# A change to a kernel

A Trainium2 kernel in raw Bass. Each change is traced through the code before it is run; then its result is given, and at the end why.

## The inputs

From the reference program:

~~~python
D_MODEL = 1024
BATCH = 1
SEQ = 256
DEPTH = 1
D_MIX = D_MODEL
D_CONV = D_MIX // 2
D_RET = D_MIX - D_CONV
N_RET_HEADS = 4
RET_HEAD_DIM = D_RET // N_RET_HEADS
CONV_WIDTH = 31
CHUNK = 128
D_FF = ((8 * D_MODEL // 3 + 255) // 256) * 256
D_PLE = 256
ROPE_BASE = 10000.0
EPS = 1e-6
D_IN = 2 * D_CONV + 4 * D_RET
DEPTH_2 = 2
GRID_W = 64
CTX_LEN = 256
N_MIXERS = 2
HEAD_DIM = 64
DA_HEADS = D_MODEL // (2 * HEAD_DIM)
NA_HEADS = D_MODEL // HEAD_DIM
NA_WIN_ROWS = 8
NA_WIN_COLS = 16
D_FF_2 = ((8 * D_MODEL + 3 * 256 - 1) // (3 * 256)) * 256
ROPE_THETA = 10000.0
Q_BLOCK = 128
_drawn_inputs = setup_inputs
def setup_inputs(seed=0):
    out = dict(first_inputs(seed))
    for name, value in second_inputs(seed + 1).items():
        if name != "x":
            out[name + "_2"] = value
    return out
def setup_inputs(seed=0):
    import zlib
    import numpy as np
    out = dict(_drawn_inputs(seed))
    spreads = {}
    factors = {'mix_pre_norm': 4.377,
     'conv_dw_b': 4.599,
     'conv_ln_w': 8.0,
     'conv_ln_b': 8.0,
     'mix_post_norm': 7.416,
     'ffn_pre_norm': 7.502,
     'ffn_post_norm': 8.0,
     'ple_post_norm': 8.0,
     'ada_b_2': 4.408,
     'norm_mix_2': 8.0,
     'norm_ffn_2': 5.067,
     'da_lambda_q1_2': 7.526,
     'da_lambda_k1_2': 8.0,
     'da_subln_2': 8.0,
     'na_rpb_2': 200.0,
     'norm_final_2': 23.274}
    for name, (base, spread) in spreads.items():
        noise = np.random.default_rng([zlib.crc32(name.encode()), seed]).standard_normal(out[name].shape)
        drawn = base * np.exp(spread * noise) if base else spread * noise
        out[name] = __import__('jax').numpy.asarray(drawn.astype(out[name].dtype))
    for name, factor in factors.items():
        out[name] = (out[name] * factor).astype(out[name].dtype)
    return out
~~~

## The kernel

This version passes the check below. Parts that the changes do not touch are left out, as marked.

~~~python
from contextlib import ExitStack
import numpy as np
import concourse.bass as bass
from concourse import mybir
F32 = mybir.dt.float32
F32R = mybir.dt.float32r
BF16 = mybir.dt.bfloat16
ALU = mybir.AluOpType
ACT = mybir.ActivationFunctionType
AX_X = mybir.AxisListType.X
P = 128
D = 1024
KT = D // P
SEQ = 256
NT = 2 * SEQ
# ... lines 16 to 19 left out
SLOTS = 4
# ... lines 21 to 24 left out
NA_H = 16
# ... lines 26 to 30 left out
class Phase:
    def __init__(self, name, step0, steps, pair0):
        self.name, self.step0, self.steps, self.pair0 = name, step0, steps, pair0
        self.per_pair = 3 if name.startswith("dn") else 1
        self.body = 1 if name == "pp" else 2 * self.per_pair
        self.iters = steps // self.body
        self.pairs = 0 if name == "pp" else steps // self.per_pair
def plan():
    out, step, pair = {}, 0, 0
    for name, steps in PHASES:
        out[name] = ph = Phase(name, step, steps, pair)
        step += steps
        pair += ph.pairs
    return out, step
PH, STEPS = plan()
UNITS = 2 * STEPS
PP0 = 2 * PH["pp"].step0
PP_ROW = 2 * PH["pg"].step0 - 2
PP_BANKS = (0, 1, 0, 7)
Q0, QP0 = 2 * PH["q0"].step0, PH["q0"].pair0
CHUNKS, CHUNK = 4, 6
WOVEN = CHUNK * (CHUNKS - 1)
ATT0 = 3 * DA_H
def chunk_unit(n):
    j, m, half = n // CHUNK, n % CHUNK // 2, n % 2
# ... lines 56 to 61 stand in the diff
NORMS = ["pre1", "c0", "post1", "fpre1", "fpost1", "ple1", "m0", "f0", "m1", "f1", "final"]
PCOLS = [("mix_pre", KT), ("mix_post", KT), ("ffn_pre", KT), ("ffn_post", KT), ("ple_post", KT), ("final", KT),
         ("n_mix", 2 * KT), ("n_ffn", 2 * KT), ("ada_b", 96), ("conv_w", CONV_T * CONV_W), ("conv_b", CONV_T),
         ("ln_w", CONV_T), ("ln_b", CONV_T), ("subln", 1), ("lam", 256)]
PAT = {}
_at = 0
# ... lines 68 to 82 left out
def section(l, part):
    return KT * ([0, 1, 4, 2, 3, 5][part] if l == 0 else part)
# ... lines 85 to 97 left out
def build(nc, wall, wada, cond, xin, pin, par, tab, tab_ret, tab_rope, tab_mask, rpb, out):
    with ExitStack() as ctx:
        sems = {}
        def S(name):
            if name not in sems:
                sems[name] = ctx.enter_context(nc.semaphore(name))
            return sems[name]
# ... lines 105 to 110 left out
        def at(name, shape, offset, dt=F32):
            size = 4 * int(np.prod(shape[1:]))
            assert offset + size <= base + arena_bytes, (name, offset + size - base - arena_bytes)
            return nc.alloc_sbuf_tensor_at(name, shape, dt, offset=offset)
# ... lines 115 to 118 left out
        class Region:
            def __init__(self, offset, size):
                self.o, self.end = offset, offset + size
            def take(self, name, shape, dt=F32):
                o = self.o
                self.o = (o + 4 * int(np.prod(shape[1:])) + 31) // 32 * 32
                assert self.o <= self.end, (name, self.o - self.end)
                return at(name, shape, o, dt)
        h = sb("h", [P, KT, NT])
        xs_at = cursor[0]
        xh = sb("xh", [P, KT, NT], F32R)
        xl = sb("xl", [P, KT, NT], F32R)
        y = sb("y", [P, KT, NT])
        y_at = cursor[0] - 4 * KT * NT
        raw = sb("raw", [P, SLOTS, HALF, 256])
        wh = sb("wh", [P, SLOTS, HALF, 256], F32R)
        wl = sb("wl", [P, SLOTS, HALF, 256], F32R)
# ... lines 136 to 140 left out
        mod = sb("mod", [P, 2, 48, 2])
        gsc = sb("gsc", [P, 2, 2, KT, 2])
        lam4 = sb("lam4", [P, 8])
        eps = sb("eps", [P, 1])
        idle = sb("idle", [P, 1])
        big_at = cursor[0]
        BIG = 4 * FT * NT * 2
        assert big_at + BIG <= base + arena_bytes, big_at + BIG - base - arena_bytes
# ... lines 149 to 154 stand in the diff
        sil = at("sil", [P, 2, NT], y_at)
        ft = at("ft", [P, 2, NT], y_at + 8 * NT)
        r = Region(big_at, BIG)
        u = r.take("u", [P, 16, SEQ])
        vb = r.take("vb", [P, 2, 512])
        up = r.take("up", [P, CONV_T, CONV_W - 1 + SEQ])
        cy = r.take("cy", [P, CONV_T, SEQ])
        sw = r.take("sw", [P, 8, SEQ])
        st = r.take("st", [P, RET_H, 384])
        on = r.take("on", [P, 2, RET_H, P])
        dt_ = r.take("dt_", [P, RET_H, 384])
        rcs = r.take("rcs", [P, 2, SEQ])
        ssq = r.take("ssq", [P, 8])
        csb = at("csb", [P, 2, D], big_at + BIG - 8 * D)
        ada = at("ada", [P, ADA_SLOTS, D], big_at + BIG - 8 * D - 4 * D * ADA_SLOTS)
        ada_late = at("ada_late", [P, 2, D], y_at + 8 * D)
        spare = (prm_at + 4 * PAT["lam"][0] + 31) // 32 * 32
        unread = nc.alloc_sbuf_tensor_at("unread", [P, D], BF16, offset=spare)
        assert r.o <= big_at + BIG - 8 * D - 4 * D * ADA_SLOTS and spare + 2 * D <= base + arena_bytes
        mix = at("mix", [P, KT, SEQ], y_at)
        r = Region(big_at + 8 * FT * SEQ, BIG - 8 * FT * SEQ - 4 * D * (ADA_SLOTS + 2))
        ptf = r.take("ptf", [P, 2, SEQ])
# ... lines 177 to 195 left out
        q1 = r.take("q1", [P, KT, SEQ])
        k1 = r.take("k1", [P, KT, NT])
        v1 = r.take("v1", [P, 4, D])
        bias = r.take("bias", [P, 2, NA_H, SEQ])
# ... lines 200 to 206 left out
        ps = ctx.enter_context(nc.psum_tensor("ps", [P, 8, 512], F32))
        landed = [S(f"landed{k}") for k in range(SLOTS)]
        hi_ready, lo_ready = S("hi_ready"), S("lo_ready")
# ... lines 210 to 212 left out
        bank_free = S("bank_free")
        def sums(name):
            return rstd_ps if name == "c0" else sums_ps
        def pair_banks(j, n, wide=False):
            if n == SEQ and wide:
                return ps[:, 2 * j:2 * j + 2, 0:SEQ]
            if n == SEQ:
                return ps[:, j, :].rearrange("p (a b) -> p a b", a=2)
            return ps[:, 2 * j:2 * j + 2, :]
        def tile_bank(j, o, n, wide=False):
# ... lines 223 to 227 left out
        rstd_ps, sums_ps, acc_ps = ps[:, 4, :], ps[:, 7, 0:NT // P], ps[:, 7, SEQ:NT]
# ... lines 229 to 233 left out
        def run(eng, ph, body, peel=0):
# ... lines 235 to 241 left out
        def pair_done(eng, ph, i, pair):
            eng.wait_ge(units_done, i * (2 * ph.body) + (2 * ph.step0 + 2 * ph.per_pair * (pair + 1) + SLOTS))
        def steps(eng, iters, per, depth, step):
# ... lines 245 to 260 left out
        class Link:
# ... lines 262 to 267 left out
            def steps(self, iters, per, depth, links, step):
# ... lines 269 to 280 left out
        def _(sp):
            def load(u_, slot, at_=None):
                sp.wait_ge(lo_ready, u_ + 1)
                sp.dma_start(raw[:, slot, :, :], wall[u_ if at_ is None else at_, :, :, :]).then_inc(landed[slot], 16)
            def swap_halves(j):
                sp.wait_ge(bank_free, QP0 + 3 * j + 2 + 2)
                for b in range(4):
                    src, dst = slice(32 * b, 32 * b + 32), slice(32 * (b ^ 1), 32 * (b ^ 1) + 32)
                    for m in range(2):
                        sp.dma_start(sww[dst, m, 2 * j:2 * j + 2, :], qk[src, m, 2 * j:2 * j + 2, 0:SEQ]).then_inc(S("swap_in"), 16)
            def load_ada(name, i, s, moved=0):
                per, slots, a0, _ = ADA_WOVEN[name]
                n = 2 * per
                if s < slots and last_tenant(name, s) is not None:
                    sp.wait_ge(ada_used, last_tenant(name, s) + 1 + ADA_SLOTS)
                sp.wait_ge(ada_used, i * n + (a0 + s + 1 + ADA_SLOTS - slots))
                if name == "gu0" and s == 0:
                    sp.wait_ge(S("xl_ready"), XL_COUNT["f0"])
                row = ada_row(i * n + a0 + s) if isinstance(i, int) else i * n + (a0 + s + moved)
                sp.dma_start(ada_slot(name, s % slots), wada[row, :, :]).then_inc(ada_landed[s % slots], 16)
            def load_bias(t, rr, kr):
                src = bass.AP(rpb.tensor, (kr + 7 - 2 * t - rr) * 31 + 15 - 63, [[1, 64], [15 * 31, NA_H], [1, 64]])
                sp.dma_start(bias[64 * rr:64 * rr + 64, t, :, 64 * kr:64 * kr + 64], src).then_inc(S("bias_in"), 16)
# ... lines 304 to 340 left out
            sp.dma_start(h[:, :, 0:SEQ], xin[:, :, 0:SEQ]).then_inc(S("x_in"), 16)
            sp.dma_start(csb[:], bass.AP(cond.tensor, 0, [[0, P], [D, 2], [1, D]])).then_inc(S("cond_in"), 16)
            for s in range(2):
                load(s, s)
            sp.dma_start(prm[:], par).then_inc(S("prm_in"), 16)
            sp.dma_start(ident[:], tab).then_inc(S("tab_in"), 16)
# ... lines 347 to 350 left out
            for u_ in range(2, 2 * PH["in_u"].steps):
                load(u_, u_ % SLOTS)
                if u_ >= 2:
                    load_ada("in_u", 0, u_ - 2)
            sp.dma_start(h[:, :, SEQ:NT], xin[:, :, SEQ:NT]).then_inc(S("ctx_in"), 16)
            at_ = 2 * PH["in_u"].steps
            for name in list(ADA_WOVEN)[1:]:
                if name == "gu0":
                    stream(at_, Q0)
                    for n in range(CHUNKS * CHUNK):
                        if n % CHUNK == 4 and n >= 10:
                            swap_halves((n - 10) // CHUNK)
                        load(Q0 + n, (Q0 + n) % SLOTS, chunk_unit(n))
                    at_ = Q0 + CHUNKS * CHUNK
                    for u_ in range(at_, at_ + 8):
                        if u_ == at_ + 4:
                            swap_halves(CHUNKS - 1)
                        load(u_, u_ % SLOTS)
                    at_ += 8
                if at_ < 2 * PH[name].step0:
                    stream(at_, 2 * PH[name].step0)
                at_ = 2 * (PH[name].step0 + PH[name].steps)
                stream(2 * PH[name].step0, at_, name)
            bias_unit = 2 * PH["q1"].step0 + SLOTS
# ... lines 375 to 381 stand in the diff
            stream(bias_unit + 16, UNITS)
            for k in range(0, KT, 4):
                sp.wait_ge(S("final_ready"), k + 4)
                sp.dma_start(out[:, k:k + 4, :], y[:, k:k + 4, 0:SEQ]).then_inc(S("stored"), 16)
            sp.wait_ge(S("stored"), 32)
        @block.gpsimd
        def _(pool):
            def low(u_, slot):
                pool.wait_ge(hi_ready, u_ + 1)
                nc.gpsimd.tensor_tensor(wl[:, slot, :, :], raw[:, slot, :, :], wh[:, slot, :, :].bitcast(F32),
                                        ALU.subtract).then_inc(lo_ready, 1)
            pool.sem_inc(lo_ready, SLOTS)
            nc.gpsimd.memset(eps[:], EPS).then_inc(S("consts"), 1)
            nc.gpsimd.memset(ones[:], 1.0).then_inc(S("consts"), 1)
            def lows(u0, u1):
                with pool.Fori(0, (u1 - u0) // SLOTS) as i:
                    for s in range(SLOTS):
                        low(i * SLOTS + (u0 + s), (u0 + s) % SLOTS)
                for u_ in range(u0 + (u1 - u0) // SLOTS * SLOTS, u1):
                    low(u_, u_ % SLOTS)
            ends = [Q0 + CHUNK, 2 * PH["wo1"].step0]
            first = 2 * PH["out"].step0
# ... lines 404 to 406 left out
            for part, tiles in enumerate((slice(0, 4), slice(4, 6))):
# ... lines 408 to 413 left out
                nc.gpsimd.tensor_tensor(at_u, at_u, sw[:, tiles, :], ALU.add).then_inc(S("ret_roped"), 1)
            def input_lows(src, xh0):
                for k in range(KT):
                    pool.wait_ge(S("xh_ready"), xh0 + k + 1)
                    nc.gpsimd.tensor_tensor(xl[:, k, 0:SEQ], src[:, k, 0:SEQ], xh[:, k, 0:SEQ].bitcast(F32), ALU.subtract)\
                        .then_inc(S("xl_ready"), 1)
# ... lines 420 to 425 left out
            def rotate(head):
                hh, hd = head % 2, head
                pool.wait_ge(bank_free, QP0 + 3 * (head // 2) + 2 + 2)
# ... lines 429 to 445 left out
                nc.gpsimd.tensor_tensor(qkl[:, hh, :, 0:SEQ], qkr[:, hh, :, 0:SEQ], qkh[:, hh, :, 0:SEQ].bitcast(F32),
                                        ALU.subtract).then_inc(S("qkr_ready"), 1)
            pool.wait_ge(S("rope_in"), 16)
            for j in range(CHUNKS):
                for head in (2 * j, 2 * j + 1):
                    u_ = Q0 + CHUNK * (j + 1) + head % 2
# ... lines 452 to 457 left out
            pool.wait_ge(bank_free, PH["v1"].pair0 + 2)
# ... lines 459 to 472 left out
        def _(act):
            def high(u_, n, slot):
                act.wait_ge(landed[slot], n * 16)
                act.wait_ge(units_done, u_ + 1)
                nc.scalar.activation(wh[:, slot, :, :], raw[:, slot, :, :], ACT.Copy).then_inc(hi_ready, 1)
            def high_step(ph, i, j):
                for half in range(2):
                    c = 2 * (ph.step0 + j + 1) + half
                    if isinstance(i, int) and c + 2 * ph.body * i >= UNITS:
                        return
                    high(i * (2 * ph.body) + c, i * (2 * ph.body // SLOTS) + (c // SLOTS + 1), c % SLOTS)
            def second_step(ph):
                for half in range(2):
                    u_ = 2 * (ph.step0 + 1) + half
# ... lines 487 to 498 left out
            def root(name, n, t0=0):
                act.wait_ge(S("sum_ready"), NORMS.index(name) + 1)
                nc.scalar.activation(rcol[:, t0 // P:n // P], sums(name)[:, t0 // P:n // P], ACT.Sqrt, scale=1.0 / D,
                                     bias=eps[:, 0:1]).then_inc(S("root_ready"), 1)
            def square_pair(ph, name, n, p, src=None):
# ... lines 504 to 510 left out
                elif n == NT and p == 3:
                    for o in range(2):
                        if o == 0:
                            act.wait_ge(S("tile_ready"), 1 + (name == "m1"))
                        else:
                            act.wait_ge(bank_free, ph.pair0 + p + 3)
                        nc.scalar.activation(new[:, o, :], src[:, 2 * p + o, 0:n], ACT.Square).then_inc(S("sq_new"), 1)
                    return
                else:
                    act.wait_ge(bank_free, ph.pair0 + p + 3)
                    src = src[:, 2 * p:2 * p + 2, 0:n]
                nc.scalar.activation(new, src, ACT.Square).then_inc(S("sq_new"), 2)
            def stream_summed(ph, name, n, src=None):
# ... lines 524 to 536 left out
                for u_ in ahead[1:]:
                    high(u_, u_ // SLOTS + 1, u_ % SLOTS)
            def norm(name, src, n, h_count=None, t0=0):
                preload(ACT.Sqrt)
                for k in range(KT):
                    if h_count is not None:
# ... lines 543 to 545 left out
            def split(sem, count0, src, n, scale=None, between=None):
                for k in range(KT):
                    if between and k in between:
                        between[k](k // 2)
                    act.wait_ge(S(sem), count0 + k + 1)
                    nc.scalar.activation(xh[:, k, 0:n], src[:, k, 0:n], ACT.Copy,
                                         scale=1.0 if scale is None else scale[:, k:k + 1]).then_inc(S("xh_ready"), 1)
            def split_shifted(count0, l, shift, n):
                for k in range(KT):
                    act.wait_ge(S("xr_ready"), count0 + k + 1)
                    for c in range(n // SEQ):
# ... lines 557 to 562 stand in the diff
                nc.scalar.activation(sq[:, k, 0:SEQ], h[:, k, 0:SEQ], ACT.Square).then_inc(S("sq_ready"), 1)
            act.wait_ge(S("cond_in"), 16)
            nc.scalar.activation(csb[:], csb[:], ACT.Silu).then_inc(S("cond_ready"), 1)
            act.wait_ge(S("consts"), 2)
            preload(ACT.Sqrt)
            root("pre1", SEQ)
            for u_ in range(2):
                high(u_, 1, u_)
            split("xr_ready", 0, y, SEQ, par_ap("mix_pre"))
# ... lines 572 to 577 left out
            def take(ph, i, j, dst, src, func):
                pair_done(act, ph, i, j)
                act.wait_ge(bank_free, i * 2 + (ph.pair0 + j + 2))
                settled(act)
                nc.scalar.activation(dst, src, func).then_inc(bank_free, 1)
            for j in range(2):
                high_step(PH["in_u"], 0, j)
# ... lines 585 to 589 left out
            def take_qkg(i):
                gate = isinstance(i, int)
                if gate:
                    act.wait_ge(bank_free, PH["in_f"].pair0 + 4 + 2)
# ... lines 594 to 619 left out
            nc.scalar.activation(ssq[:], ssq[:], ACT.Sqrt, scale=1.0 / P, bias=eps[:, 0:1]).then_inc(S("ret_root"), 1)
# ... lines 621 to 625 left out
            for c in range(CONV_T):
                nc.scalar.activation(mix[:, c, :], cy[:, c, :], ACT.Silu, scale=par_ap("ln_w", c, 1),
                                     bias=par_ap("ln_b", c, 1)).then_inc(S("mix_conv"), 1)
                act.wait_ge(S("mix_conv"), c + 1)
                nc.scalar.activation(xh[:, c, 0:SEQ], mix[:, c, :], ACT.Copy).then_inc(S("xh_ready"), 1)
            act.wait_ge(S("mix_ret"), 1)
            for c in range(CONV_T, KT):
                nc.scalar.activation(xh[:, c, 0:SEQ], mix[:, c, :], ACT.Copy).then_inc(S("xh_ready"), 1)
# ... lines 634 to 637 left out
            def take_pp(pair):
                if pair < 3:
                    act.wait_ge(S("pp_ready"), pair + 1)
                else:
                    act.wait_ge(units_done, PP0 + 2 + SLOTS)
# ... lines 643 to 650 left out
            def gate_up(ph, n, f0):
                def body(i, ahead=0):
                    for j in range(2):
# ... lines 654 to 658 left out
                        act.wait_ge(bank_free, i * 2 + (ph.pair0 + j + 3))
# ... lines 660 to 669 left out
            stream_summed(PH["dn"], "fpost1", SEQ)
            second_step(PH["pg"])
            split("h_ready", KT, h, SEQ)
            ph = PH["pg"]
            preload(ACT.Sigmoid)
            for p in range(4):
                if p:
                    high_step(ph, 0, p)
# ... lines 678 to 683 stand in the diff
            act.dma_start(rope[:], tab_rope).then_inc(S("rope_in"), 16)
# ... lines 685 to 697 stand in the diff
                    def exps(w):
                        q, k3, r6, b = w % 2, w % 3, w % 6, 4 - 4 * set_of(w)
                        act.wait_ge(S("s_max"), w + 1)
                        if w >= 2:
                            act.wait_ge(S("pt_psum"), w - 1)
                        for m in range(2):
                            for t in range(1 if k3 < 2 else 2):
                                c = slice(0, 512) if k3 < 2 else slice(t * 256, t * 256 + 256)
                                nc.scalar.activation(e2[:, q, m, c], ps[:, b + m, c], ACT.Exp, scale=0.125,
                                                     bias=sm[:, r6, 2 * t + m:2 * t + m + 1],
# ... lines 708 to 724 left out
                    for w in range(WOVEN):
# ... lines 726 to 730 left out
                        u_ = Q0 + CHUNK + 2 + w
# ... lines 732 to 744 left out
                    nc.scalar.activation(ort[:], ort[:], ACT.Sqrt, scale=1.0 / P, bias=eps[:, 0:1]).then_inc(S("da_root"), 1)
                    for t in range(4):
                        for b in range(2):
                            act.wait_ge(S("o_t"), 2 * t + b + 1)
                            nc.scalar.activation(xh[:, 4 * b:4 * b + 4, t * P:t * P + P],
                                                 ps[:, b + 2 * (t % 2), :].rearrange("p (a b) -> p a b", a=4), ACT.Copy,
                                                 scale=par_ap("subln")).then_inc(S("oh_ready"), 1)
                else:
# ... lines 753 to 758 left out
                    def step(i, w):
# ... lines 760 to 764 left out
                        if live(i, w, KT // 2, 4):
# ... lines 766 to 768 left out
                            for m in range(2):
                                nc.scalar.activation(e1[:, q, m, :], ps[:, 2 * q + m, :], ACT.Exp, bias=sm1[:, w, 2 + m:3 + m],
                                                     accum_out=sm1[:, w, 4 + m:5 + m]).then_inc(S("ne_ready"), 1)
                    steps(act, KT // 2, 4, 2, step)
                    for t in range(2):
                        for b in range(2):
                            act.wait_ge(S("no_t"), 2 * t + b + 1)
                            nc.scalar.activation(xh[:, 4 * b:4 * b + 4, t * P:t * P + P].rearrange("p a (r c) -> p a r c", c=64),
                                                 ps[:, b + 2 * t, :].rearrange("p (a r c) -> p a r c", a=4, c=64)[:, :, :, ::-1],
                                                 ACT.Copy)\
# ... lines 779 to 785 stand in the diff
                stream_summed(PH[f"dn{l}"], ("m1", "final")[l], n, h)
        @block.tensor
        def _(pe):
            def unit_ready(ph, i, j, half):
                c = 2 * (ph.step0 + j) + half
                pe.wait_ge(lo_ready, i * (2 * ph.body) + (c + 1 + SLOTS))
                return c % SLOTS
            def banks_ready(ph, i, pair):
                pe.wait_ge(bank_free, i * 2 + (ph.pair0 + pair + 1))
# ... lines 795 to 798 left out
            def features(ph, n, a=xh, b=xl, ktiles=KT, fresh=None, wide=False):
                def body(i):
                    for j in range(ph.body):
                        pair = j // ph.per_pair
                        if j % ph.per_pair == 0:
                            banks_ready(ph, i, pair)
                        for half in range(2):
                            slot = unit_ready(ph, i, j, half)
                            k0 = 2 * HALF * (j % ph.per_pair) + HALF * half
                            for o in range(2):
                                c = slice(o * P, o * P + P)
                                for kk in range(min(HALF, ktiles - k0)):
                                    k = k0 + kk
                                    if fresh and o == 0 and pair == 0:
                                        sem, n0, each = fresh
                                        pe.wait_ge(S(sem), n0 + each * (k + 1))
                                    mm = three(tile_bank(pair, o, n, wide), wh[:, slot, kk, c], wl[:, slot, kk, c],
                                               a[:, k, 0:n], b[:, k, 0:n], k == 0 and (n == NT or wide or o == 0), k == ktiles - 1)
                            mm.then_inc(units_done, 1)
                run(pe, ph, body)
# ... lines 819 to 842 left out
            def norm_sum(name, n, t0=0, waiting=(0, 0, 0)):
# ... lines 844 to 852 left out
                if name in SUMMED:
                    s_ = list(SUMMED).index(name)
                    new, acc = square_sums(name, n)
                    pe.wait_ge(S("acc_ready"), 3 * s_ + 3)
                    pe.wait_ge(bank_free, PH[SUMMED[name]].pair0 + 5)
# ... lines 858 to 862 left out
                else:
                    tiles = sum(KT for other in NORMS[:m] if other not in SUMMED)
                    for k in range(KT):
                        pe.wait_ge(S("sq_ready"), tiles + k + 1)
                        mm = column(sq[:, k, :], k == 0, k == KT - 1)
                        if k < KT - 1:
                            keep_busy(waiting[0], 0)
                mm.then_inc(S("sum_ready"), 1)
                if name in SPREAD:
                    keep_busy(waiting[1], 0)
# ... lines 873 to 879 stand in the diff
            pe.sem_inc(units_done, SLOTS)
            for name, n in (("ns_ready", 4),
                            ("npt_psum", 4), ("npv_done", 2)):
                pe.sem_inc(S(name), n)
            pe.wait_ge(S("consts"), 2)
            keep_busy(34, 0)
            norm_sum("pre1", SEQ, waiting=(0, 3, 14))
            features(PH["in_u"], SEQ, fresh=("xl_ready", 0, 1))
            features(PH["in_f"], SEQ)
            tokens(PH["in_v"], 2)
            norm_sum("c0", NT, SEQ)
            pe.wait_ge(bank_free, PH["out"].pair0 + 2)
# ... lines 892 to 949 left out
            features(PH["gu"], SEQ, fresh=("xl_ready", 2 * KT, 1))
            features(PH["dn"], SEQ, fh[SEQ], fl[SEQ], FT, fresh=("f_lo", 2, 1))
            norm_sum("fpost1", SEQ, waiting=(8, 3, 24))
            features(PH["pg"], SEQ, fresh=("xl_ready", 3 * KT, 1))
            norm_sum("ple1", SEQ, waiting=(12, 3, 14))
            for l in range(2):
# ... lines 956 to 962 stand in the diff
                        pair, m, half = n // 2, n % CHUNK // 2, n % 2
                        slot, b = (Q0 + n) % SLOTS, 2 * (pair % 2)
                        if part == 0:
                            if half == 0:
                                pe.wait_ge(bank_free, QP0 + pair + 1)
                            pe.wait_ge(lo_ready, Q0 + n + 1 + SLOTS)
                        if m < 2:
                            c = slice(part * P, part * P + P)
# ... lines 971 to 977 stand in the diff
                            for t in range(2 * part, 2 * part + 2):
                                o = ps[:, b + part, (t % 2) * 256:(t % 2) * 256 + 256]
                                for kk in range(HALF):
                                    k = HALF * half + kk
                                    xa, xb = xh[:, k, t * P:t * P + P], xl[:, k, t * P:t * P + P]
# ... lines 983 to 989 left out
                    def reuse(w, sem, each):
                        if w == WOVEN + 1:
                            pe.wait_ge(bank_free, PH["wo0"].pair0 + 2)
# ... lines 993 to 1015 left out
                    def values(w):
                        q, head, k3, b = w % 2, w // 3, w % 3, 7 - 4 * set_of(w)
                        reuse(w, "o_taken", 1)
                        pe.wait_ge(bank_free, QP0 + 3 * (head // 2) + 3 + 2)
# ... lines 1020 to 1057 left out
                else:
# ... lines 1059 to 1085 left out
                    def first_scores():
                        pe.wait_ge(bank_free, PH["wo1"].pair0 + 1)
                        nscores(0, 0)
                    def step(i, w):
                        first = isinstance(i, int) and i == 0
                        if first and w == 1:
                            nturn(0, 0)
                            pe.wait_ge(bank_free, PH["wo1"].pair0 + 2)
# ... lines 1094 to 1118 left out
        def _(dve):
# ... lines 1120 to 1129 left out
            V.tensor_reduce(lam4[:, 0:2], y[:, 0:2, 0:64], AX_X, ALU.add).then_inc(S("lam_dot"), 1)
            xh_count = [0]
# ... lines 1132 to 1142 left out
            def scale_in(src, n, gain):
                def scaled(k):
                    V.tensor_tensor(y[:, k, 0:n], src[:, k, 0:n], rstd_ps[:, 0:n], ALU.mult).then_inc(S("xr_ready"), 1)
                def low(k):
                    xh_count[0] += 1
                    dve.wait_ge(S("xh_ready"), xh_count[0])
                    V.scalar_tensor_tensor(xl[:, k, 0:n], y[:, k, 0:n], gain[:, k:k + 1], xh[:, k, 0:n].bitcast(F32),
                                           ALU.mult, ALU.subtract).then_inc(S("xl_ready"), 1)
                lagged(scaled, low, 2)
            def modulate(l, w, n):
                parts = [slice(c * SEQ, c * SEQ + SEQ) for c in range(n // SEQ)]
                def scaled(k):
                    for c, t in enumerate(parts):
                        ins = V.scalar_tensor_tensor(y[:, k, t], h[:, k, t], gsc[:, l, w, k, c:c + 1], rstd_ps[:, t],
                                                     ALU.mult, ALU.mult)
                    ins.then_inc(S("xr_ready"), 1)
                def low(k):
                    for c, t in enumerate(parts):
                        xh_count[0] += 1
                        dve.wait_ge(S("xh_ready"), xh_count[0])
# ... lines 1163 to 1168 stand in the diff
                    return
                per, slots, a0, _ = ADA_WOVEN[ph.name]
                late = ph.name in ("gu0", "dn0")
                dve.wait_ge(S("cond_psum"), 6 if late else 2 if ph.name == "in_u" else 4)
                both = csb_late if late else csb_ps
                for s in range(per * j, per * j + per):
                    dve.wait_ge(ada_landed[s % slots],
                                i * (16 * 2 * per // slots) + 16 * (slot_tenants(ph.name, s % slots) + s // slots + 1))
                    at_ = bass.ds(i * (2 * per) + (a0 + s), 1)
# ... lines 1178 to 1186 left out
            def modulation(l, parts):
                last_row = l * ADA_UNITS + max(section(l, part) for part in parts) + KT
# ... lines 1189 to 1195 left out
                for w, name in enumerate(("n_mix", "n_ffn")):
                    if 1 + 3 * w in parts:
                        o = section(l, 1 + 3 * w)
                        V.scalar_tensor_tensor(gsc[:, l, w, :, :], mod[:, l, o:o + KT, :], 1.0,
                                               par_ap(name, l * KT, KT).unsqueeze(2).to_broadcast([P, KT, 2]),
                                               ALU.add, ALU.mult).then_inc(S("gsc_ready"), 1)
                dve.wait_ge(S("gsc_ready"), 2 * (l + 1))
            def low_tile(src, n, k):
                xh_count[0] += 1
                dve.wait_ge(S("xh_ready"), xh_count[0])
                V.tensor_tensor(xl[:, k, 0:n], src[:, k, 0:n], xh[:, k, 0:n].bitcast(F32), ALU.subtract)\
                    .then_inc(S("xl_ready"), 1)
# ... lines 1208 to 1210 left out
            def add_normed(src, gain):
# ... lines 1212 to 1214 left out
                def add(k):
                    post[0] += 1
                    dve.wait_ge(S("post_scaled"), post[0])
                    V.tensor_tensor(h[:, k, 0:SEQ], h[:, k, 0:SEQ], src[:, k, 0:SEQ], ALU.add).then_inc(S("h_ready"), 1)
                lagged(scaled, add, 1)
            def add_squares(name, n, p):
                new, acc = square_sums(name, n)
                dve.wait_ge(S("sq_new"), 8 * list(SUMMED).index(name) + 2 * p + 2)
                if n == NT:
                    if p:
                        link(V.tensor_tensor(acc, acc, new[:, 0, :], ALU.add))
                        V.tensor_tensor(acc, acc, new[:, 1, :], ALU.add).then_inc(S("acc_ready"), 1)
                        dve.wait_ge(S("acc_ready"), 3 * list(SUMMED).index(name) + p + 1)
                    else:
                        V.tensor_tensor(acc, new[:, 0, :], new[:, 1, :], ALU.add).then_inc(S("acc_ready"), 1)
                        dve.wait_ge(S("acc_ready"), 3 * list(SUMMED).index(name) + 1)
                    return
                if p:
                    link(V.tensor_tensor(acc_ps, new[:, 0, :], acc_ps, ALU.add))
                else:
                    link(V.tensor_copy(acc_ps, new[:, 0, :]))
                if p < 2:
                    V.tensor_tensor(acc_ps, new[:, 1, :], acc_ps, ALU.add).then_inc(S("acc_ready"), 1)
                else:
# ... lines 1239 to 1253 stand in the diff
                    condition(ph, p // 2, p % 2)
                    if p:
                        add_squares(norm, SEQ, p - 1)
                    dve.wait_ge(S("sq_new"), 8 * list(SUMMED).index(norm) + 2 * p + 2)
                    V.tensor_scalar(dst[:, 2 * p:2 * p + 2, 0:SEQ], pair_banks(p % 2, SEQ), 1.0, None, ALU.mult)\
                        .then_inc(bank_free, 1)
            def take_tokens(ph, tiles, dst, within=None):
                def body(i):
                    for j in range(2):
# ... lines 1263 to 1265 left out
                        pair_done(dve, ph, i, j)
                        V.tensor_scalar(dst[:, :, bass.ds(i * 512 + 256 * j, 256)],
                                        ps[:, 2 * j:2 * j + tiles // 2, :].rearrange("p a (b c) -> p (a b) c", b=2),
                                        1.0, None, ALU.mult).then_inc(bank_free, 1)
                run(dve, ph, body, ph.iters - 1 if within else 0)
            def take_gated(ph, n, l, w, norm):
                for p in range(4):
# ... lines 1273 to 1285 left out
                    ins.then_inc(bank_free, 1)
            def gate_up(ph, n, f0):
                def body(i):
                    for j in range(2):
# ... lines 1290 to 1292 left out
                        V.tensor_tensor(ft[:, j, 0:n], sil[:, j, 0:n], tile_bank(j, 1, n), ALU.mult).then_inc(bank_free, 1)
                        dve.wait_ge(S("f_hi"), i * 2 + (f0 + j + 1))
                        f1 = bass.ds(i * 2 + j, 1)
                        V.tensor_tensor(fl[n][:, f1, :].rearrange("p a b -> p (a b)"), ft[:, j, 0:n],
                                        fh[n][:, f1, :].rearrange("p a b -> p (a b)").bitcast(F32),
                                        ALU.subtract).then_inc(S("f_lo"), 1)
# ... lines 1299 to 1304 left out
            for j in range(2):
                pair_done(dve, ph, 1, j)
                dve.wait_ge(bank_free, ph.pair0 + 4 + j)
                V.tensor_tensor(up[:, 2 * j:2 * j + 2, CONV_W - 1:], pair_banks(j, SEQ), u[:, 2 * j:2 * j + 2, :],
                                ALU.mult).then_inc(bank_free, 1)
            dve.wait_ge(bank_free, ph.pair0 + 4 + 2)
            for c in range(CONV_T):
                V.tensor_scalar(conv_ps[:, c, :], up[:, c, 0:SEQ], par_ap("conv_w", c * CONV_W, 1), par_ap("conv_b", c, 1),
                                ALU.mult, ALU.add).then_inc(S("conv_tap"), 1)
            cw0 = PAT["conv_w"][0]
            with dve.Fori(1, CONV_W - 1) as i:
                for c in range(CONV_T):
                    dve.wait_ge(S("conv_tap"), i * CONV_T + (c - CONV_T + 1))
                    V.scalar_tensor_tensor(conv_ps[:, c, :], up[:, c, bass.ds(i, SEQ)], prm[:, bass.ds(i + (cw0 + c * CONV_W), 1)],
                                           conv_ps[:, c, :], ALU.mult, ALU.add).then_inc(S("conv_tap"), 1)
            last = CONV_W - 1
            for c in range(CONV_T):
                dve.wait_ge(S("conv_tap"), last * CONV_T + (c - CONV_T + 1))
                V.scalar_tensor_tensor(cy[:, c, :], up[:, c, last:last + SEQ], par_ap("conv_w", c * CONV_W + last, 1),
                                       conv_ps[:, c, :], ALU.mult, ALU.add).then_inc(S("conv_tap"), 1)
# ... lines 1325 to 1329 left out
            V.tensor_tensor(u[:, 10:12, :], u[:, 10:12, :], sw[:, 6:8, :], ALU.add).then_inc(S("ret_k_roped"), 1)
# ... lines 1331 to 1338 left out
            V.tensor_reduce(ssq[:], on[:].rearrange("p a b c -> p (a b) c"), AX_X, ALU.add).then_inc(S("ret_ssq"), 1)
# ... lines 1340 to 1358 left out
            V.tensor_tensor(ptl[:], ptf[:], pth[:].bitcast(F32), ALU.subtract).then_inc(S("p_lo"), 1)
# ... lines 1360 to 1363 left out
            for k in range(KT):
                V.scalar_tensor_tensor(y[:, k, 0:SEQ], h[:, k, 0:SEQ], par_ap("ffn_pre", k, 1), rstd_ps[:, 0:SEQ],
                                       ALU.mult, ALU.mult).then_inc(S("xr_ready"), 1)
            xh_count[0] += KT
            gate_up(PH["gu"], SEQ, 0)
            take_summed(PH["dn"], y, "fpost1")
            recip("fpost1", SEQ)
            add_normed(y, par_ap("ffn_post"))
            xh_count[0] += KT
            dve.wait_ge(S("pp_taken"), 4)
            modulation(0, (0, 1, 3, 4, 2))
            for p in range(4):
                if p:
                    add_squares("ple1", SEQ, p - 1)
# ... lines 1378 to 1383 stand in the diff
                n = NT if l == 0 else SEQ
# ... lines 1385 to 1391 stand in the diff
                        dve.wait_ge(units_done, Q0 + 2 * pair + 2 + SLOTS)
                        src = ps[:, b:b + 2, :]
                        if m < 2:
                            V.tensor_scalar(qk[:, m, 2 * j:2 * j + 2, :], src, 1.0, None, ALU.mult).then_inc(bank_free, 1)
                        else:
                            V.tensor_scalar(vv[:, :, 256 * j:256 * j + 256], src.rearrange("p a (b c) -> p (a b) c", b=2),
                                            1.0, None, ALU.mult).then_inc(bank_free, 1)
# ... lines 1399 to 1411 left out
                    def combine(w):
                        q, k3, r6 = w % 2, w % 3, w % 6
                        dve.wait_ge(S("e_ready"), 4 * (w + 1))
                        tiles = 1 if k3 < 2 else 2
# ... lines 1416 to 1460 left out
                    for t in range(4):
                        for b in range(2):
                            dve.wait_ge(S("oh_ready"), 2 * t + b + 1)
                            x_ = (slice(None), slice(4 * b, 4 * b + 4), slice(t * P, t * P + P))
                            V.scalar_tensor_tensor(xl[x_], ps[:, b + 2 * (t % 2), :].rearrange("p (a b) -> p a b", a=4),
# ... lines 1466 to 1472 stand in the diff
                    for t in range(2):
                        V.tensor_tensor(bias[:, t, :, :], bias[:, t, :, :], mask[:].unsqueeze(1).to_broadcast([P, NA_H, SEQ]),
                                        ALU.add).then_inc(S("masked"), 1)
                    def nmax(i, w):
                        q, t, r4 = w % 2, w % 2, w
                        dve.wait_ge(S("ns_ready"), i * 4 + (w + 5))
                        heads = bass.ds(i * 4 + 2 * (w // 2), 2)
                        pair = ps[:, 2 * q:2 * q + 2, :]
                        link(V.tensor_tensor(pair[:, :, 0:SEQ], pair[:, :, 0:SEQ], bias[:, t, heads, :], ALU.add))
                        link(V.tensor_reduce(sm1[:, r4, 0:2], pair, AX_X, ALU.max))
                        V.tensor_scalar(sm1[:, r4, 2:4], sm1[:, r4, 0:2], -1.0, None, ALU.mult).then_inc(S("ns_max"), 1)
                    def ntake(i, w):
# ... lines 1485 to 1487 left out
                        V.tensor_tensor(o1[:, t, bass.ds(i * 256 + (w // 2) * P, P)].rearrange("p (m c) -> p m c", m=2),
# ... lines 1489 to 1500 left out
                    for t in range(2):
                        for b in range(2):
                            dve.wait_ge(S("oh_ready"), 8 + 2 * t + b + 1)
                            x_ = (slice(None), slice(4 * b, 4 * b + 4), slice(t * P, t * P + P))
                            V.tensor_tensor(xl[x_].rearrange("p a (r c) -> p a r c", c=64),
                                            ps[:, b + 2 * t, :].rearrange("p (a r c) -> p a r c", a=4, c=64)[:, :, :, ::-1],
                                            xh[x_].bitcast(F32).rearrange("p a (r c) -> p a r c", c=64), ALU.subtract).then_inc(S("nol_ready"), 1)
# ... lines 1508 to 1608 left out
~~~

## The check

Each version is built for the chip and then run in the instruction-level simulator with its race detector on. The run must end, and the outputs must be finite and agree with the reference within bounds. A version can fail by a data race, a semaphore race, a deadlock, NaN or inf, wrong values, a read of memory that it has not written, or a refusal by the build. The simulator fills memory that was never written with NaN and refuses most reads of bytes that still belong to an earlier tile. The race detector takes semaphore waits and drains, with what follows from them, as order. Queue order serves between TensorE's matmuls and transposes, except in the row-tile case below; on another engine it does not order a compute instruction's write after an earlier compute instruction's read, whatever the distance. It also counts as data races, when nothing orders them, two engines on one PSUM bank and 32-partition quadrant, reads included; two matmuls from different row tiles of one tiling mode into one bank and quadrant; and two Pool instructions in which different Q7 cores both read or both write the same 16 partitions, the cores being counted from each operand's start partition. A wait on an engine's compute instruction covers its earlier compute instructions. Most reads of SBUF or PSUM bytes last written under another tensor's name are refused, padding included.

## Change 1, to the kernel above

~~~diff
--- before.py
+++ after.py
@@ -56,6 +56,7 @@
     return Q0 + 8 * m + 2 * j + half
 def set_of(w):
     return 1 if w >= WOVEN and w % 2 else 0
+CTX_TILES = (range(0, 3), range(3, 6), range(6, KT))
 XL_COUNT = {"m0": 6 * KT, "f0": 8 * KT, "m1": 10 * KT, "f1": 11 * KT}
 SPREAD = ["pre1", "post1", "fpre1", "fpost1", "ple1", "m0", "f0", "m1", "f1", "final"]
 SUMMED = {"post1": "out", "fpost1": "dn", "ple1": "pg", "f0": "wo0", "m1": "dn0", "f1": "wo1", "final": "dn1"}
@@ -149,6 +150,7 @@
         prm_at = (big_at + BIG + 31) // 32 * 32
         prm = at("prm", [P, NPAR], prm_at)
         sq = at("sq", [P, KT, NT], xs_at)
+        yc = at("yc", [P, KT, SEQ], big_at)
         fh = {SEQ: at("fh1", [P, FT, SEQ], big_at, F32R), NT: at("fh2", [P, FT, NT], big_at, F32R)}
         fl = {SEQ: at("fl1", [P, FT, SEQ], big_at + 4 * FT * SEQ, F32R),
               NT: at("fl2", [P, FT, NT], big_at + 4 * FT * NT, F32R)}
@@ -375,7 +377,7 @@
             stream(at_, bias_unit)
             for n in range(16):
                 load(bias_unit + n, (bias_unit + n) % SLOTS)
-                if n == 0:
+                if n == 1:
                     sp.wait_ge(S("xl_ready"), XL_COUNT["m1"])
                     sp.dma_start(mask[:], tab_mask).then_inc(S("mask_in"), 16)
                 load_bias(n // 8, n // 4 % 2, n % 4)
@@ -557,6 +559,11 @@
                         t = slice(c * SEQ, c * SEQ + SEQ)
                         nc.scalar.activation(xh[:, k, t], y[:, k, t], ACT.Identity,
                                              bias=mod[:, l, section(l, shift) + k, c:c + 1]).then_inc(S("xh_ready"), 1)
+            def split_part(count0, l, c, tiles, src):
+                for k in tiles:
+                    act.wait_ge(S("xr_ready"), count0 + k + 1)
+                    nc.scalar.activation(xh[:, k, c * SEQ:c * SEQ + SEQ], src[:, k, :], ACT.Identity,
+                                         bias=mod[:, l, section(l, 0) + k, c:c + 1]).then_inc(S("xh_ready"), 1)
             act.sem_inc(S("ne_ready"), 4)
             act.wait_ge(S("x_in"), 16)
             for k in range(KT):
@@ -678,6 +685,8 @@
                     square_pair(ph, "ple1", SEQ, p - 1, ppo)
                 pair_done(act, ph, 0, p)
                 nc.scalar.activation(pair_banks(p % 2, SEQ), pair_banks(p % 2, SEQ), ACT.Sigmoid).then_inc(S("sigm_ready"), 1)
+                if p < 3:
+                    split_part(2 * KT, 0, 1, CTX_TILES[p], yc)
             square_pair(ph, "ple1", SEQ, 3, ppo)
             preload(ACT.Sqrt)
             root("ple1", SEQ)
@@ -685,13 +694,21 @@
             for l in range(2):
                 if l == 0:
                     norm("m0", h, SEQ, 2 * KT)
-                split_shifted((2 + 2 * l) * KT, l, 0, NT)
+                split_part((3 + 2 * l) * KT, l, 0, range(KT), y[:, :, 0:SEQ])
                 if l == 0:
                     preload(ACT.Exp)
                     for u_ in range(Q0 + 2, Q0 + CHUNK + 2):
                         high(u_, u_ // SLOTS + 1, u_ % SLOTS)
                 else:
-                    for name in ("q1", "k1", "v1"):
+                    high_step(PH["q1"], 0, 0)
+                    for k in range(KT):
+                        split_part(6 * KT, 1, 1, (k,), y[:, :, SEQ:NT])
+                        if k in (2, 5):
+                            u_ = 2 * PH["q1"].step0 + 4 + k // 3
+                            high(u_, u_ // SLOTS + 1, u_ % SLOTS)
+                    for j in range(2, PH["q1"].steps):
+                        high_step(PH["q1"], 0, j)
+                    for name in ("k1", "v1"):
                         stream_only(PH[name])
                     preload(ACT.Exp)
                 if l == 0:
@@ -779,7 +796,7 @@
                                 .then_inc(S("oh_ready"), 1)
                 n = NT if l == 0 else SEQ
                 stream_summed(PH[f"wo{l}"], f"f{l}", n, h)
-                split_shifted((3 + 2 * l) * KT, l, 3, n)
+                split_shifted((4 + 3 * l) * KT, l, 3, n)
                 if l == 0:
                     condition_to(csb_late)
                 gate_up(PH[f"gu{l}"], n, FT * (l + 1))
@@ -873,7 +890,7 @@
                     if m == 0:
                         pe.wait_ge(S("tab_in"), 16)
                     pe.wait_ge(S("rcol_ready"), m + 1)
-                    for t in range(4 if name == "m0" else n // P):
+                    for t in range(4 if name == "fpost1" else n // P):
                         mm = nc.tensor.transpose(rstd_ps[:, t * P:t * P + P], rcol[:, t:t + 1].to_broadcast([P, P]), ident[:])
                     mm.then_inc(S("rstd_ready"), 1)
                     keep_busy(waiting[2], 0)
@@ -956,7 +973,8 @@
                 n = NT if l == 0 else SEQ
                 norm_sum(f"m{l}", NT if l else SEQ, waiting=(6 if l else 1, 3, 26))
                 if l == 1:
-                    features(PH["q1"], n, fresh=("xl_ready", XL_COUNT["m1"] - 2 * KT, 2), wide=True)
+                    features(PH["q1"], n, fresh=("xl_ready", XL_COUNT["m1"] - 2 * KT, 1), wide=True)
+                    pe.wait_ge(S("xl_ready"), XL_COUNT["m1"])
                     features(PH["k1"], NT)
                 if l == 0:
                     def project(n, part):
@@ -971,7 +989,7 @@
                             for kk in range(HALF):
                                 k = HALF * half + kk
                                 if part == 0 and pair == 0:
-                                    pe.wait_ge(S("xl_ready"), XL_COUNT["m0"] - 2 * KT + 2 * (k + 1))
+                                    pe.wait_ge(S("xl_ready"), XL_COUNT["m0"] - KT + k + 1)
                                 mm = three(ps[:, b + part, :], wh[:, slot, kk, c], wl[:, slot, kk, c], xh[:, k, :], xl[:, k, :],
                                            k == 0, k == KT - 1)
                         else:
@@ -1163,6 +1181,20 @@
                         V.scalar_tensor_tensor(xl[:, k, t], y[:, k, t], mod[:, l, section(l, 3 * w) + k, c:c + 1],
                                                xh[:, k, t].bitcast(F32), ALU.add, ALU.subtract).then_inc(S("xl_ready"), 1)
                 lagged(scaled, low, 2)
+            def modulate_part(l, c, tiles, lows, to):
+                t = slice(c * SEQ, c * SEQ + SEQ)
+                tiles, lows = list(tiles), list(lows)
+                for n_ in range(max(len(tiles), len(lows))):
+                    for k in tiles[n_:n_ + 1]:
+                        V.scalar_tensor_tensor(to[:, k, :], h[:, k, t], gsc[:, l, 0, k, c:c + 1], rstd_ps[:, t],
+                                               ALU.mult, ALU.mult).then_inc(S("xr_ready"), 1)
+                    for k in lows[n_:n_ + 1]:
+                        if k is None:
+                            continue
+                        xh_count[0] += 1
+                        dve.wait_ge(S("xh_ready"), xh_count[0])
+                        V.scalar_tensor_tensor(xl[:, k, t], to[:, k, :], mod[:, l, section(l, 0) + k, c:c + 1],
+                                               xh[:, k, t].bitcast(F32), ALU.add, ALU.subtract).then_inc(S("xl_ready"), 1)
             mod_flat = mod[:].rearrange("p l t c -> p (l t) c")
             def condition(ph, i, j):
                 if ph.name not in ADA_WOVEN:
@@ -1239,15 +1271,12 @@
                     V.tensor_tensor(acc, new[:, 1, :], acc_ps, ALU.add).then_inc(S("acc_ready"), 1)
                 dve.wait_ge(S("acc_ready"), 3 * list(SUMMED).index(name) + p + 1)
             post = [0]
-            def take(ph, n, dst, falling=False, scale=1.0, wide=False):
+            def take(ph, n, dst):
                 def body(i):
                     for j in range(2):
                         pair_done(dve, ph, i, j)
-                        src, to = pair_banks(j, n, wide), dst[:, bass.ds(i * 4 + 2 * j, 2), 0:n]
-                        if falling:
-                            src = src.rearrange("p a (r c) -> p a r c", c=64)[:, :, :, ::-1]
-                            to = to.rearrange("p a (r c) -> p a r c", c=64)
-                        V.tensor_scalar(to, src, scale, None, ALU.mult).then_inc(bank_free, 1)
+                        V.tensor_scalar(dst[:, bass.ds(i * 4 + 2 * j, 2), 0:n], pair_banks(j, n), 1.0, None, ALU.mult)\
+                            .then_inc(bank_free, 1)
                 run(dve, ph, body)
             def take_summed(ph, dst, norm):
                 for p in range(4):
@@ -1378,6 +1407,7 @@
                 dve.wait_ge(S("sigm_ready"), p + 1)
                 V.tensor_tensor(ppo[:, 2 * p:2 * p + 2, :], ppo[:, 2 * p:2 * p + 2, :], pair_banks(p % 2, SEQ), ALU.mult)\
                     .then_inc(bank_free, 1)
+                modulate_part(0, 1, CTX_TILES[p] if p < 3 else (), CTX_TILES[p - 1] if p else (), yc)
             recip("ple1", SEQ)
             add_normed(ppo, par_ap("ple_post"))
             for l in range(2):
@@ -1385,7 +1415,7 @@
                 if l:
                     modulation(1, range(6))
                 recip(f"m{l}", NT if l else SEQ)
-                modulate(l, 0, NT)
+                modulate_part(l, 0, range(KT), [None, None] + list(range(KT)), y[:, :, 0:SEQ])
                 if l == 0:
                     def take_pair(pair):
                         j, m, b = pair // 3, pair % 3, 2 * (pair % 2)
@@ -1466,7 +1496,16 @@
                                                    par_ap("subln"), xh[x_].bitcast(F32), ALU.mult, ALU.subtract)\
                                 .then_inc(S("ol_ready"), 1)
                 else:
-                    take(PH["q1"], SEQ, q1, falling=True, scale=0.125, wide=True)
+                    def take_query(p):
+                        pair_done(dve, PH["q1"], 0, p)
+                        src = pair_banks(p % 2, SEQ, True).rearrange("p a (r c) -> p a r c", c=64)[:, :, :, ::-1]
+                        to = q1[:, 2 * p:2 * p + 2, :].rearrange("p a (r c) -> p a r c", c=64)
+                        V.tensor_scalar(to, src, 0.125, None, ALU.mult).then_inc(bank_free, 1)
+                    modulate_part(1, 1, range(0, 5), [None, None] + list(range(0, 3)), y[:, :, SEQ:NT])
+                    take_query(0)
+                    modulate_part(1, 1, range(5, KT), range(3, KT), y[:, :, SEQ:NT])
+                    for p in range(1, 4):
+                        take_query(p)
                     take(PH["k1"], NT, k1)
                     dve.wait_ge(S("bias_in"), 16 * 16)
                     dve.wait_ge(S("mask_in"), 16)
~~~

### Trace

1. Hunks in order.
 - `CTX_TILES` = 0-2, 3-5, 6-7.
 - New tensor `yc`, 8 KiB at `big_at`.
 - SP: the `mask` wait and DMA move from `n == 0` to `n == 1`.
 - ACT: `split_part`; three calls inside the `pg` loop; the layer splits become token halves; q1's raw units are rounded between context tiles.
 - ACT: the count for the f split becomes `(4 + 3 * l) * KT`.
 - PE: four rstd transposes at `fpost1` instead of `m0`; q1 and project wait on one `xl_ready` per tile; a full wait comes before k1.
 - DVE: `modulate_part`, its calls in `pg` and in both layers, a plainer `take`, and `take_query`.

2. Counts of `xr_ready`. Mix takes 0-7, then ffn 8-15. The context part in `pg` uses base 16 = 2*KT. Layer 0's own half uses base 24 = 3*KT. f0 uses 4*KT = 32. Layer 1's own half uses (3+2)*KT = 40, its context 6*KT = 48, and f1 (4+3)*KT = 56. DVE produces in this order with one increment per tile. The counts close.

3. Counts of `xl_ready`. pg's own tiles are the fourth KT, so the context lows are 33-40 and layer 0's own lows 41-48 = `XL_COUNT["m0"]` = 48. Project waits 48 - 8 + k + 1 = 41..48, right. f0 adds 16, giving 64. m1 adds 16, giving 80: q1 waits 65..72 for the own half, then 80. f1 gives 88. All agree with the table. On DVE, `xh_count[0] += KT` after add_normed has already passed the pg split, so the context lows wait 33 and up, which ACT makes after pg's own split. Closed.

4. Does the context rstd exist in pg? `rstd_ps` is bank 4. c0 leaves the context columns of `rcol`, because its root runs from t0 = SEQ. The `fpost1` transposes now write columns 256-511. The ple1 and m0 transposes write columns 0-255. By the Trainium skill's PSUM page, `first_mm` clears bits and not data, so the context values stay. DVE reads them before its `recip("ple1")`, whose `rcol_ready` the next PE write awaits. No bank 4 clash appears there.

5. Who last held `yc`'s bytes? fh1 tiles 0-7. The first write follows the DVE wait on `pg` pair 0, after the PE reads of `dn`. DVE writes `yc`, increments `xr_ready`, ACT waits and reads, and DVE's low waits `xh_ready`. Both reads are under the name `yc`. In trip p=0 tiles 0-2 are written; p=1 writes 3-5 and lowers 0-2; p=2 writes 6-7 and lowers 3-5; p=3 lowers 6-7. ACT splits 0-2, 3-5 and 6-7 before its next pair, so nothing circles. The addresses of `rope` and `square_sums` are left out; no verdict rests on them.

6. Does `norm("m0", h, SEQ, ...)` harm the context half now in xh? `sq` aliases xh with the same layout, and n = SEQ names columns 0-255 only, as far as the printed call shows. The context half is at 256-511. Closed on the printed lines.

7. Layer 1 cycle test. Let q = 2*PH["q1"].step0, so `bias_unit` = q+4. ACT issues highs q+2 and q+3, splits context k=0,1,2, then high(q+4), then k=3,4,5, then high(q+5), then 6 and 7. `xl_ready` = 80 therefore needs units q+4 and q+5 landed. SP loads q+4 at n=0 and q+5 at n=1, both before the wait for 80. DVE: writes 0-4, lows 0-2, `take_query(0)` after units q and q+1, then 5-7. ACT's k=5 needs that query take, which needs only highs q and q+1. No cycle.

8. What did the moved wait cover besides the mask? The loop body is:
`load(bias_unit + n, ...)`, then `if n == 1: sp.wait_ge(S("xl_ready"), XL_COUNT["m1"])`, then `load_bias(n // 8, n // 4 % 2, n % 4)`.
Before the change, n=0 waited for 80 before `load_bias(0, 0, 0)`. Now that DMA leaves after `load(q+4)` alone. It writes `bias[0:64, 0, :, 0:64]`. Question: what else holds it behind the end of dn0?

9. The bytes. q1 takes 8192, k1 16384, v1 16384, so bias starts 40960 into their region. 72 KiB for these four fits only the 88 KiB big area (BIG = 4*22*512*2 = 90112), though the region's start line is left out. With a start at `big_at`, heads 0-3 of t=0 start at 40960 + 1024*head. fh2 tile f starts at 2048*f, so tiles 20 and 21 occupy 40960-45056. Heads 4-15 fall in fl2 tiles 0-5. dn0 reads fh2 tiles 20 and 21 in the last unit of each pair, the last being unit q-1 (6 units, four tiles each, 20-21 in the sixth).

10. The order that remains. `load(q+4)` waits `lo_ready` >= q+5. With the initial 4 this means low(q) is done. low(q) waits `hi_ready` q+1, and high(q) waits `units_done` >= q+1, which with its initial 4 means unit q-4 is done. Units q-3, q-2 and q-1 are not covered. Could ACT place high(q) after the end of dn0? `stream_summed` ends with `for u_ in ahead[1:]: high(...)`, so the first of the ahead units is rounded apart from, and before, the rest. Its exact line is left out. Placement of high(q) behind the last `bank_free` wait would close the gap.

11. Could another SP wait close it? `stream(at_, bias_unit)` holds only `lo_ready` waits of lower value. dn0's ada loads wait on `ada_used`, not on the last matmul. The bias wait on DVE (`bias_in`) is a consumer's wait. On the printed lines the n=0 bias write is unordered with unit q-1's reads of fh2.

12. `take_query`: wide banks 0-1 or 2-3, source step -1, scale 0.125, the same operands as the removed arguments; each pair adds one `bank_free`. The context half of y is separate from y's own half. Nothing further arises.

13. Weighing: counts, the queue cycle and `yc` hold. The one access that lost its cover is the first bias DMA over dn0's operands. The forecast is a data race, with doubt from the left-out position of high(q) and the region start.

Verdict before the run: it fails with a data race (chance of passing: 30 in 100).

### Result

The version failed with a data race.

~~~text
RaceCondition: Single-core race (core 0)
READ(fh2_69) without proper synchronization with prior op WRITE(bias_108) that updates bias_in to 16, but this READ only waited on bias_in >= 0. The prior op is SDMA packets on HWDGE queue of SP (qSPDynamicHW) engines 0,1,2,3,4,5,6,7,8,9,10,11,12,13,14,15 (#350 on engine 0).
Prior Instruction I-849 :  SP DMACopy out=[dt.float32@bias_108_set:[[8192, 64], [256, 16], [1, 64]]] in=[dt.float32@rpb_set+169:[[1, 64], [465, 16], [1, 64]]] queue=qSPDynamicHW mode=Copy oob_is_err=True cce_op=AluOpType.bypass single_packet=False ant_dge_precooked=False  update:S[bias_in]+=16
Current Instruction I-6688 :  PE Matmult wait:S[lo_ready]>=R[PE_tmp_6685] out=[dt.float32@ps_set+1024:[[4096, 128], [1, 512]]] in=[dt.float32r@fh2_69_set+10240:[[11264, 128], [1, 512]], dt.float32r@wh_54_set+1024:[[4096, 128], [1, 128]]] start_tensor_calc=False stop_tensor_calc=False tile_size=(128, 128) tile_position=(0, 0) 
~~~

## Trying a fix

Steps 8 to 11 found this: `bias_108` is the n=0 `load_bias`, and `fh2_69` plus 10240 is tile 20 of dn0. That DMA again needs `xl_ready` at 80, but behind `load(q+5)`: waiting at n=0 would close a cycle through ACT's high(q+5).

~~~diff
--- before.py
+++ after.py
@@ -381,5 +381,7 @@
                     sp.wait_ge(S("xl_ready"), XL_COUNT["m1"])
                     sp.dma_start(mask[:], tab_mask).then_inc(S("mask_in"), 16)
-                load_bias(n // 8, n // 4 % 2, n % 4)
+                    load_bias(0, 0, 0)
+                if n:
+                    load_bias(n // 8, n // 4 % 2, n % 4)
             stream(bias_unit + 16, UNITS)
             for k in range(0, KT, 4):
~~~

All sixteen bias DMAs now leave after `xl_ready` reaches 80, which DVE gives only after layer 1's norm and so after dn0's last matmul. Their total on `bias_in` stays 256. Units q+4 and q+5 are still loaded before the wait, so the queue cycle stays open. The risk left is a later fault in layer 1's halves that this race hid, which the printed lines do not show. Chance of passing: 88 in 100.

The patched version passed the check.

The run confirms that deferring the n=0 bias DMA behind 80 clears the race without closing a cycle; the patched version was not run on a chip. The patch cures the fault. It gives up that DMA's possible overlap with `load(q+5)` and layer 1's context split, which dn0's end alone did not require. By the printed counts, an SP wait for `units_done` >= q+4 before `load_bias(0, 0, 0)` at `n == 0` would also cover unit q-1; that version was not run.

## Why change 1 failed

The code decides the case: a DMA that reuses a matmul's operand bytes needs a semaphore path that covers the last matmul reading them. Before the change the wait for 80 at `n == 0` gave that path, since DVE's m1 lows follow the m1 norm, which PE computes after dn0's matmuls.

After the change only the lo, hi and units chain stands between that DMA and TensorE, and it does not reach unit q-1, so on a chip the bias could replace operands still being read.

The trace in hindsight. Step 10 decided it: the lo, hi and units chain covers only unit q-4, while step 9 put the last `fh2` tiles under `bias`.

Steps 9 and 10 leaned on left-out lines: the start of the region that holds `q1` and `bias`, and the place of high(q). Step 11 also took the left-out body of `stream` as read. The result settles the main doubt: `bias` does overlap `fh2` tile 20, and no unseen wait ordered the DMA after that read in dn0. Recounted, `xr_ready` bases 16, 24, 32, 40, 48 and 56 and `xl_ready` totals 48, 64, 80 and 88 hold. Step 7's absence of a cycle also agrees with the patched version, which keeps both loads ahead of the wait for 80.

To carry over. When a wait is moved later in a DMA-issuing loop, list every transfer that used to follow it. For each, check that the waits left still cover the last reads and writes of the destination's bytes, under whatever name, and the last write of its source.
